# Two-stream two-layer transformer with gated mixers, Fourier branch and modulated feed-forward blocks

A Trainium2 kernel in Tile, and a series of changes to it. Each change is traced through the code, then its result is given.

The kernel runs two `mix1`/`ffn1` layers and then two layers of `ffn2s`, `mix2` and a final feed-forward block, over streams `xs` and `cs` kept on chip. Each product made by `mm3` is three TensorE matmuls on operands split in a high and a low part; ScalarE makes the high part and VectorE the low one, in `parts`. `ffn2s` forms all but its first `NU` pairs of up-projections from seven block products over tiles that `sums` prepares, collects them as `g` tiles chunk by chunk, and multiplies them down in the `dn` loop. Modulation columns come from the queue `self.mods`: `mod_step` loads a weight tile of tag `wm` at `s == 0` and reads it once for each stream that the queue lists for that column. Tiles of one tag share a fixed number of slots, so the order of first writes and last reads of each tag decides what may run, with `issue_after` adding order on an engine.

## The kernel

This version passes the check below. Parts that the changes do not touch are left out, as marked.

~~~python
import math
from contextlib import ExitStack
import numpy as np
import concourse.bass as bass
import concourse.tile as tile
from concourse import mybir
from concourse.masks import make_identity
F32 = mybir.dt.float32
F32R = mybir.dt.float32r
BF16 = mybir.dt.bfloat16
AF = mybir.ActivationFunctionType
ALU = mybir.AluOpType
AX = mybir.AxisListType
P = 128
D = 1024
KD = 8
T = 256
DFF = 2816
KF = DFF // P
HF = KF // 2
LAYERS = 2
NU = 2
CHUNKS = ((0, 8), (8, 15), (15, 22))
EPS = 1e-6
NEG = -1e30
ATT_SCALE = 96.0 ** -0.5
_C1 = {}
_C2 = {}
def _columns(table, widths):
    o = 0
    for name, n in widths:
        table[name] = (o, n)
        o += n
    return o
# ... lines 35 to 37 left out
NF = 176
# ... lines 39 to 41 left out
def _cols(v):
    return v.reshape(-1, P).T
def _wtiles(w, cols):
    k, n = w.shape
    return w.reshape(k // P, P, n // cols, cols).transpose(2, 1, 0, 3)
def _qk_gain(g, rope):
    a = np.array(g, np.float32)
    if rope:
        a[:16] = 1.0
    return np.concatenate([a, a])
def host_arrays(inp):
# ... lines 53 to 67 left out
    def ups(wu):
        pairs = wu.reshape(LAYERS, D, 2, KF, P).transpose(0, 1, 3, 2, 4).reshape(LAYERS, D, 2 * DFF)
        return np.stack([_wtiles(pairs[l], P) for l in range(LAYERS)])
    def downs(wd):
        return wd.reshape(LAYERS, 2, HF, P, KD, P).transpose(0, 1, 4, 3, 2, 5)
    o["w1u"] = ups(f["w_up"])
    o["w1d"] = downs(f["w_down"])
    def downs2(wd):
        return wd.reshape(LAYERS, KF, P, KD, P).transpose(0, 3, 2, 1, 4)
    o["w2u1"], o["w2d1"] = ups(f["ffn1_w_in_2"]), downs2(f["ffn1_w_out_2"])
    o["w2u2"], o["w2d2"] = ups(f["ffn2_w_in_2"]), downs2(f["ffn2_w_out_2"])
    o["wm"] = f["w_mod_2"].reshape(LAYERS, D, 72, P).transpose(0, 2, 3, 1)
    kr = 1664 + np.arange(32)
    krs = 1664 + (np.arange(32) ^ 8)
# ... lines 82 to 97 left out
    def put(t, table, name, l, v):
        s, n = table[name]
        t[l, :, s:s + n] = v
# ... lines 101 to 170 left out
class Net:
    def __init__(self, tc, ctx, aps, out):
        self.tc, self.nc, self.ctx, self.a, self.out = tc, tc.nc, ctx, aps, out
        pool = lambda name, bufs=1, **kw: ctx.enter_context(tc.tile_pool(name=name, bufs=bufs, **kw))
# ... lines 175 to 183 left out
    def nm(self, s):
        self.nid += 1
        return f"{self.phase}{s}{self.nid}"
    def t(self, tag, shape, bufs, dt=F32, pool=None):
        return (pool or self.big).tile(shape, dt, tag=tag, bufs=bufs, name=self.nm(tag))
    def ps(self, tag="ps", bufs=4):
        return self.psum.tile([P, 512], F32, tag=tag, bufs=bufs, name=self.nm(tag))
    def psc(self):
        return self.ps("sc", 2)
    def ptp(self):
        return self.ps("tp", 2)
    def f1(self):
        return self.t("f1", [P, 256], 4)
    def nq(self):
        return self.t("nq", [P, 256], 2)
    def f2(self):
        if self.p_second:
            return self.t("f2", [P, 512], 3, pool=self.p_second)
        return self.t("f2", [P, 512], 4, pool=self.p_first)
    def r4(self, *shape, more=False):
        if more:
            x = self.t("r4b", [P, 1028], 8, F32R, pool=self.p_second)
        else:
            x = self.t("r4", [P, 1028], 15, F32R)
        n = 1
        for v in shape:
            n *= v
        x = x[:, :n]
        if shape:
            names = "abcd"[:len(shape)]
            x = x.rearrange(f"p ({' '.join(names)}) -> p {' '.join(names)}",
                            **{n: s for n, s in zip(names[1:], shape[1:])})
        return x
    def raw(self, src):
        a, b = src.shape[1:]
        x = self.t("raw", [P, 1024], 4)[:, :a * b].rearrange("p (a b) -> p a b", a=a)
        self.nc.sync.dma_start(x, src)
        return x
    def weights(self, src, raw=None):
        a, b = src.shape[1:]
        x = self.raw(src) if raw is None else raw
        hi = self.t("whi", [P, 1024], 4, F32R)[:, :a * b].rearrange("p (a b) -> p a b", a=a)
        lo = self.t("wlo", [P, 1024], 4, F32R)[:, :a * b].rearrange("p (a b) -> p a b", a=a)
        if self.hold == 0:
            with self.tc.issue_after(self.root[0].ins), self.tc.issue_after(self.root[1].ins):
                self.split = self.parts(hi, lo, x)[1]
        else:
            self.split = self.parts(hi, lo, x)[1]
        self.hold -= 1
        return hi, lo
    def weights_half(self, src):
        x = self.raw(src)
        w = self.t("wm", [P, D], 2, F32R).rearrange("p (h a b) -> p h a b", h=2, a=4)
        self.parts(w[:, 0], w[:, 1], x)
        return w[:, 0], w[:, 1]
    def parts(self, hi, lo, src):
        act = self.nc.scalar.copy(hi, src)
        return act, self.nc.vector.tensor_tensor(lo, src, hi, ALU.subtract)
    def mm3(self, ps, L, R, st, sp, skip=False):
        mm = self.nc.tensor.matmul
        mm(ps, L[0], R[0], start=st, stop=False, skip_group_check=skip)
        mm(ps, L[0], R[1], start=False, stop=False, skip_group_check=skip)
        mm(ps, L[1], R[0], start=False, stop=sp, skip_group_check=skip)
# ... lines 247 to 259 left out
    def norm_fin(self, st, w=256, f=1.0):
        nc = self.nc
        ps = self.ptp()[:, :w]
        nc.tensor.matmul(ps, self.ones, st["S"], start=True, stop=False)
        nc.tensor.matmul(ps, self.ones, st["q"], start=False, stop=True)
        return self.rsqrt(ps, w, f)
# ... lines 266 to 279 left out
    def setup(self):
        nc, c = self.nc, self.const
        self.ident = c.tile([P, P], F32, name="ident")
        make_identity(nc, self.ident)
        self.ones = c.tile([P, P], F32, name="ones")
        nc.vector.memset(self.ones, 1.0 / D)
        self.eps_sq = c.tile([P, 1], F32, name="eps_sq")
        nc.vector.memset(self.eps_sq, 1.0 / EPS ** 2)
        self.eps = c.tile([P, 1], F32, name="eps")
        nc.scalar.activation(self.eps, self.eps_sq, AF.Abs_reciprocal_sqrt)
        self.xs = c.tile([P, KD, T], F32, name="xs")
        gx = c.tile([P, 32], F32, name="gx")
# ... lines 292 to 322 left out
        self.M = [[[c.tile([P, 24], F32, name=f"M{l}{s}{i}") for i in range(3)] for s in range(2)] for l in range(LAYERS)]
        self.A, self.B, self.G = {}, {}, {}
    def setup_later(self):
# ... lines 326 to 329 left out
        self.pf = c.tile([P, LAYERS, NF], F32, name="pf")
        nc.sync.dma_start(self.pf, p1[:, :, 0:NF])
        self.p2 = c.tile([P, LAYERS, N2], F32, name="p2")
        nc.sync.dma_start(self.p2, self.a["p2"].rearrange("l p n -> p l n"))
        self.cond = c.tile([P, 2, D], F32, name="cond")
# ... lines 335 to 352 left out
    def ctx_root(self):
        st = {}
        for i in range(2):
            x = self.raw(self.a["cT"][:, 4 * i:4 * i + 4, :])
            for j in range(4):
                self.norm_add(st, 4 * i + j, KD, x[:, j, :])
        self.Rc = self.t("Rc", [P, T], 1, pool=self.const)
        self.nc.vector.tensor_copy(self.Rc, self.norm_fin(st))
    def warm(self, after):
        x = self.t("warm", [P, 1], 2, pool=self.const)
        with self.tc.issue_after(after.ins):
            self.nc.scalar.activation(x, self.eps_sq, AF.Abs_reciprocal_sqrt)
        self.eps = x
    def c1(self, l, name, i, n=1):
        o = _C1[name][0] + i
        return self.pf[:, l, o:o + n] if o < NF else self.p1[:, l, o - NF:o - NF + n]
    def c2(self, l, name, i, n=1):
        o, _ = _C2[name]
        return self.p2[:, l, o + i:o + i + n]
    def queue_mods(self):
        for l in range(LAYERS):
            for step in range(3):
                for j in range(24):
                    for s in range(1 if l == 1 and 24 * step + j >= 40 else 2):
                        self.mods.append((l, step, j, s))
    def mod_step(self, n, upto=(LAYERS,)):
        nc = self.nc
        with self.tc.issue_after(self.split.ins):
            while n and self.mods and self.mods[0] < upto:
                n -= 1
                l, step, j, s = self.mods.pop(0)
                if s == 0:
                    self.wm = self.t("wm", [P, D], 2)
                    nc.sync.dma_start(self.wm, self.a["wm"][l, 24 * step + j])
                junk = self.t("junk", [P, D], 1, BF16)
                nc.vector.scalar_tensor_tensor(junk, self.wm, 1.0, self.cond[:, s, :], ALU.mult, ALU.mult,
                                               accum_out=self.M[l][s][step][:, j:j + 1])
    def mod_in(self, l, step):
# ... lines 391 to 393 left out
        for s in range(2):
# ... lines 395 to 397 left out
            M = self.M[l][s][step]
            nc.vector.tensor_tensor(self.BB[:, :, s], M[:, 0:8], self.c2(l, "b_mod", 24 * step, 8), ALU.add)
            A = self.t("MA", [P, 8], 4, pool=self.p_second)
# ... lines 401 to 403 left out
    def mod_out(self, l, step):
        nc = self.nc
        self.mod_step(999, (l, step, 24))
        for s in range(2):
            if s == 1 and l == 1 and step >= 1:
                continue
            G = self.t("MG", [P, 8], 4, pool=self.p_second)
# ... lines 411 to 413 left out
            self.G[s] = G
    def mod_gate(self, l, step, d):
        self.mod_step(999, (l, step, 17 + d))
        if d == 0:
            for s in range(2):
                self.G[s] = self.t("MG", [P, 8], 4, pool=self.p_second)
        for s in range(2):
            self.nc.vector.tensor_scalar(self.G[s][:, d:d + 1], self.M[l][s][step][:, 16 + d:17 + d],
                                         self.c2(l, "b_mod", 24 * step + 16 + d), 0.5, ALU.add, ALU.mult)
    def h1(self, gain, R):
        nc = self.nc
        for k in range(KD):
            if k % 2 == 0:
                pair = self.r4(2, 2, T)
            f = self.f1()
            nc.vector.scalar_tensor_tensor(f, self.xs[:, k, :], gain[:, k:k + 1], R, ALU.mult, ALU.mult)
            self.parts(pair[:, k % 2, 0, :], pair[:, k % 2, 1, :], f)
            yield pair[:, k % 2, 0, :], pair[:, k % 2, 1, :]
    def add_x(self, st, d, ps, f=1.0):
        last = self.nc.vector.scalar_tensor_tensor(self.xs[:, d, :], ps, f, self.xs[:, d, :], ALU.mult, ALU.add)
        self.norm_add(st, d, KD, self.xs[:, d, :])
        if self.gain is not None:
            self.gained(d)
        return last
# ... lines 438 to 447 left out
    def mix1(self, l, R):
# ... lines 449 to 465 left out
        QK = [[self.t("gt", [P, 4 * T], 4, pool=big)[:, :n].rearrange("p (a b) -> p a b", b=64) for n in (1024, 384)]
              for _ in range(2)]
        V = [self.t("V1", [P, 640], 2, pool=big) for _ in range(2)]
# ... lines 469 to 507 left out
        for c in range(4):
# ... lines 509 to 513 left out
            for q in range(4):
                W = first[q] if q < len(first) else self.weights(a["w1q"][l, c, q])
# ... lines 516 to 555 left out
        Y = {}
# ... lines 557 to 567 left out
        def work(k):
            if 0 <= k < len(heads):
                next(heads[k])
        def more(n):
            for _ in range(n):
                if fill:
                    fill.pop(0)()
                if conv:
                    with self.tc.issue_after(self.split.ins):
                        next(conv, None)
# ... lines 578 to 614 left out
    def load_next(self):
        self.first = [self.weights(x) for x in self.next]
    def norm_end(self, st, cols=False):
        self.hold = 0
        R = self.norm_fin(st)
        if cols:
            root = self.root
            self.cols = self.token_root(st)
            self.root = root
        return R
    def token_root(self, st):
        nc = self.nc
        ps = self.ptp()[:, :2]
        for tt in range(2):
            c = slice(tt * P, tt * P + P)
            nc.tensor.matmul(ps[:, tt:tt + 1], st["S"][:, c], self.ones[:, 0:1], start=True, stop=False)
            nc.tensor.matmul(ps[:, tt:tt + 1], st["q"][:, c], self.ones[:, 0:1], start=False, stop=True)
        return self.rsqrt(ps, 2)
    def times(self, src, h, n=T, bank=None):
        W = src if isinstance(src, tuple) else self.weights(src)
        ps = (bank or self.ps)()[:, :n]
        for k in range(KD):
            self.mm3(ps, (W[0][:, k, :], W[1][:, k, :]), h[k], k == 0, k == KD - 1)
        return ps
# ... lines 639 to 655 left out
    def conv(self, l, us, Y):
# ... lines 657 to 687 left out
        R = self.rsqrt(ps, T, 4.0)
# ... lines 689 to 704 left out
    def heads1(self):
        yt = self.r4(2, 2, T)
        return [(yt[:, j, 0, :], yt[:, j, 1, :]) for j in range(2)], yt
    def attend1(self, l, kind, p, qkT, V, yt):
# ... lines 709 to 752 left out
        PT = self.t("r4", [P, 1028], 15)[:, :1024].rearrange("p (a b c) -> p a b c", a=2, b=2)
# ... lines 754 to 766 left out
        if swa:
            dst = slice(64 * p, 64 * p + 64)
            for e in range(2):
                self.parts(yt[dst, e, 0, :], yt[dst, e, 1, :], py[rows[e], :])
        else:
            self.parts(yt[:, p, 0, :], yt[:, p, 1, :], py)
        yield
    def values(self, py, V, PT):
        n = len(V)
        for kt in range(n):
            for e in range(2):
                d = slice(64 * e, 64 * e + 64)
                self.nc.tensor.matmul(py[d, :], V[kt][:, d], PT[e][kt], start=kt == 0, stop=kt == n - 1)
    def gates(self, l, n, h):
        nc = self.nc
        def unit(d):
            self.phase = f"g{n}"
            if d % 4 == 0:
                self.gt[n, d // 4] = self.t("gt", [P, 4 * T], 4, pool=self.p_first).rearrange("p (a b) -> p a b", a=4)
            ps = self.times(self.a["w1g"][l, 8 * n + d], h)
            nc.scalar.activation(self.gt[n, d // 4][:, d % 4, :], ps, AF.Tanh, scale=0.5,
                                 bias=self.g["hb", l][:, 8 * n + d:8 * n + d + 1])
        return [lambda d=d: unit(d) for d in range(KD)]
    def branch(self, l, n, Y, mixed):
        nc = self.nc
        W = {}
        def unit(c, j):
# ... lines 794 to 805 left out
            else:
                tmp = self.f2().rearrange("p (a b) -> p a b", a=2)
                nc.vector.scalar_tensor_tensor(tmp, gt, 1.0, ps, ALU.add, ALU.mult)
                nc.vector.tensor_tensor(m, m, tmp, ALU.add)
        return [lambda c=c, j=j: unit(c, j) for c in range(2) for j in range(2)]
    def ffn1(self, l, R):
        nc, a = self.nc, self.a
# ... lines 813 to 816 left out
        W = self.weights(a["w1u"][l, 2])
        h = list(self.h1(self.g["g_ffn", l], R))
        self.phase = "up"
        g = []
        for j in range(KF):
            if j % 2 == 0:
                pair = self.r4(2, 2, T)
            us = []
            for i in range(2):
                if j:
                    ps = self.times(W if 2 * j + i == 2 else a["w1u"][l, 2 * j + i], h)
                else:
                    ps = self.f1()
                    nc.vector.tensor_tensor(ps, first[i], R, ALU.mult)
                if l == 1 and j % 3 == 2 and i == 0:
                    self.mod_step(1, (0, 0, 16))
                c = KF * i + j
                u = self.f1()
                nc.scalar.activation(u, ps, AF.Identity, bias=self.c1(l, "fb", c), scale=self.c1(l, "fw", 44 + c))
                nc.vector.scalar_tensor_tensor(u[:, 1:T], ps[:, 0:T - 1], self.c1(l, "fw", c), u[:, 1:T],
                                               ALU.mult, ALU.add)
                nc.vector.scalar_tensor_tensor(u[:, 0:T - 1], ps[:, 1:T], self.c1(l, "fw", 88 + c), u[:, 0:T - 1],
                                               ALU.mult, ALU.add)
                us.append(u)
            s = self.f1()
            act = nc.scalar.activation(s, us[0], AF.Silu)
            if l == 0 and j == 8:
                with self.tc.issue_after(act.ins):
                    nc.scalar.activation(self.cond, self.cond, AF.Silu)
            nc.vector.tensor_tensor(s, s, us[1], ALU.mult)
            self.parts(pair[:, j % 2, 0, :], pair[:, j % 2, 1, :], s)
            g.append((pair[:, j % 2, 0, :], pair[:, j % 2, 1, :]))
        st = {}
        self.phase = "dn"
        for d in range(KD):
            if l == 1 and d == 5:
                self.mod_in(0, 0)
                for k in range(5):
                    self.ahead(0, k, 0)
            ps = self.ps()[:, :T]
            for half in range(2):
                for k0, k1 in ((0, 6), (6, 11)):
                    W = self.weights(a["w1d"][l, half, d, :, k0:k1, :])
                    if k0 == 0 and (l == 0 or d < 4):
                        self.mod_step(1, (0, 0, 16))
                    if l == 1 and d in (5, 6):
                        k = 4 * (d - 5) + 2 * half + (k0 > 0)
                        with self.tc.issue_after(self.split.ins):
                            self.ahead(1, k, 0)
                    for k in range(k0, k1):
                        kk = half * HF + k
                        self.mm3(ps, (W[0][:, k - k0, :], W[1][:, k - k0, :]), g[kk], kk == 0, kk == KF - 1)
            if d == KD - 1:
                self.load_next()
            self.add_x(st, d, ps)
            if l == 1 and d >= 5:
                self.ahead(0, d, 0)
            if d == 5:
                self.warm(st["sq"])
        return self.norm_end(st, l == 0)
    def h2(self, s, R, x, k):
        nc = self.nc
        X = (self.xs, self.cs)[s]
        c = slice(s * T, s * T + T)
        f = self.f1()
        nc.vector.scalar_tensor_tensor(f, X[:, k, :], self.A[s][:, k:k + 1], R, ALU.mult, ALU.mult)
        b = self.B[s][:, k:k + 1]
        nc.scalar.activation(x[:, 0, c], f, AF.Identity, bias=b)
        nc.vector.scalar_tensor_tensor(x[:, 1, c], f, b, x[:, 0, c], ALU.add, ALU.subtract)
    def streams(self, Rs, ss, xs, third):
        for s in ss:
            for k in range(KD):
                if k == 5 and s == 0:
                    W = self.weights(third)
                self.h2(s, Rs[s], xs[k], k)
        return W
    def ahead(self, s, d, n4):
        nc = self.nc
        if d == 0 and s == 0:
            self.pre2 = {}
        if d not in self.pre2:
            x = self.r4(1028, more=d >= n4)
            self.pre2[d] = [[x[:, o:o + n] for o in (b, b + n)] for b, n in ((0, T + 2), (516, T))]
        if s == 0:
            b = [y[:, T:T + 2] for y in self.pre2[d][0]]
            self.parts(b[0], b[1], self.BB[:, d, :])
        x = [y[:, 0:T] for y in self.pre2[d][s]]
        X = (self.xs, self.cs)[s][:, d, :]
        a = self.A[s][:, d:d + 1]
        nc.scalar.activation(x[0], X, AF.Copy, scale=a)
        nc.vector.scalar_tensor_tensor(x[1], X, a, x[0], ALU.mult, ALU.subtract)
    def firsts(self, ns, more=()):
        Ws = self.first + list(more)
        pairs = []
        for j in range(len(Ws) // 2):
            pss = [self.psc() if j % 2 else self.ps() for _ in range(2)]
            pc = self.ps() if ns == 2 else None
            pss = [x[:, 0:T + 2] for x in pss] + [pc[:, i * T:i * T + T] for i in range(2) if ns == 2]
            pairs.append(pss)
            W = [w if isinstance(w, tuple) else None for w in Ws[2 * j:2 * j + 2]]
            for s, i in [(s, i) for s in range(ns) for i in range(2)] if j == 0 else [(s, i) for i in range(2) for s in range(ns)]:
                if W[i] is None:
                    W[i] = self.weights(Ws[2 * j + i])
                for k in range(KD):
                    self.mm3(pss[2 * s + i], (W[i][0][:, k, :], W[i][1][:, k, :]), self.pre2[k][s], k == 0, k == KD - 1)
        return pairs
    def rooted(self, outs, pss, Rs):
        nc = self.nc
        b = self.t("bs", [P, 4], 2, pool=self.p_second)
        for i in range(2):
            nc.vector.tensor_copy(b[:, 2 * i:2 * i + 2], pss[i][:, T:T + 2])
        for s, R in enumerate(Rs):
            for i in range(2):
                nc.vector.tensor_tensor(outs[i][:, s * T:s * T + T], pss[2 * s + i][:, 0:T], R, ALU.mult)
        return b
    def first_two(self, h):
        W = self.first
        pss = [self.ps()[:, :T] for _ in W]
        for k in range(KD):
            for w, ps in zip(W, pss):
                self.mm3(ps, (w[0][:, k, :], w[1][:, k, :]), h[k], k == 0, k == KD - 1)
        return pss
    def gated_add(self, s, d, ps):
        X = (self.xs, self.cs)[s]
        return self.nc.vector.scalar_tensor_tensor(X[:, d, :], ps, self.G[s][:, d:d + 1], X[:, d, :],
                                                   ALU.mult, ALU.add)
    def sums(self, Rs, more):
        nc = self.nc
        X = (self.xs, self.cs)
        self.B7 = {n: [] for n in ("x1", "x2", "c2", "t1", "t2", "t3", "t4")}
        tiles = (self.r4(1024, more=m) for m in more)
        def h(out, s, k):
            nc.vector.scalar_tensor_tensor(out, X[s][:, k, :], self.A[s][:, k:k + 1], Rs[s], ALU.mult, ALU.mult)
            nc.scalar.activation(out, out, AF.Identity, bias=self.B[s][:, k:k + 1])
        def two(f, a, b):
            x = next(tiles).rearrange("p (a b) -> p a b", a=2)
            self.parts(x[:, 0], x[:, 1], f)
            self.B7[a].append((x[:, 0, :T], x[:, 1, :T]))
            self.B7[b].append((x[:, 0, T:], x[:, 1, T:]))
        for k in range(4):
            c1, t3 = self.f1(), self.f1()
            f, f1 = self.f2(), self.f2()
            h(c1, 1, k)
            h(f[:, T:], 1, k + 4)
            nc.vector.tensor_tensor(t3, f[:, T:], c1, ALU.subtract)
            h(f1[:, :T], 0, k)
            nc.vector.tensor_tensor(f1[:, T:], f1[:, :T], c1, ALU.subtract)
            two(f1, "x1", "t1")
            nc.vector.scalar_tensor_tensor(f[:, :T], f1[:, T:], -1.0, f[:, T:], ALU.mult, ALU.subtract)
            two(f, "t2", "c2")
            f1 = self.f2()
            h(f1[:, :T], 0, k + 4)
            nc.vector.scalar_tensor_tensor(f1[:, T:], f[:, :T], -1.0, f1[:, :T], ALU.mult, ALU.subtract)
            two(f1, "x2", "t4")
            if k % 2 == 0:
                y = next(tiles).rearrange("p (a b) -> p a b", a=4)
            o = 2 * (k % 2)
            self.parts(y[:, o], y[:, o + 1], t3)
            self.B7["t3"].append((y[:, o], y[:, o + 1]))
    def seven(self, gate, up):
        nc = self.nc
        r1, r2 = self.raw(gate), self.raw(up)
        h = slice(0, 4), slice(4, 8)
        s = self.t("es", [P, 1024], 2, pool=self.p_second).rearrange("p (a b) -> p a b", a=8)
        W = {}
        def split(x, a, b=None):
            n = x.shape[1]
            hi, lo = [self.t(t, [P, 1024], 4, F32R)[:, :n * P].rearrange("p (a b) -> p a b", a=n)
                      for t in ("whi", "wlo")]
            self.split = self.parts(hi, lo, x)[1]
            W[a] = hi[:, h[0]], lo[:, h[0]]
            if b:
                W[b] = hi[:, h[1]], lo[:, h[1]]
        add = lambda o, a, b: nc.vector.tensor_tensor(o, a, b, ALU.add)
        split(r1, "11", "12")
        nc.sync.dma_start(s[:, h[1]], up[:, h[0]])
        nc.gpsimd.dma_start(s[:, h[1]], up[:, h[1]], accum_op=ALU.add)
        nc.gpsimd.dma_start(r2[:, h[0]], gate[:, h[0]], accum_op=ALU.add)
        add(s[:, h[0]], s[:, h[1]], r1[:, h[0]])
        split(s, "s2", "s1")
        split(r2, "s3", "22")
        add(r1[:, h[1]], s[:, h[0]], r1[:, h[1]])
        split(r1[:, h[1]], "s4")
        return W
    def product(self, ps, W, B, st, sp):
        for k in range(4):
            self.mm3(ps, (W[0][:, k, :], W[1][:, k, :]), self.B7[B][k], st and k == 0, sp and k == 3, True)
    def begin(self, gate, up):
        nc = self.nc
        u = {"W": self.seven(gate, up)}
        W = u["W"]
        u["r1"] = r1 = self.ps()[:, :T]
        self.product(r1, W["11"], "x1", True, False)
        m1 = self.f1()
        nc.scalar.copy(m1, r1)
        r2 = self.ps()[:, :T]
        self.product(r2, W["12"], "x2", True, True)
        u["y"] = self.f2()
        nc.vector.tensor_tensor(u["y"][:, :T], m1, r2, ALU.add)
        nc.scalar.activation(u["y"][:, :T], u["y"][:, :T], AF.Silu)
        return u
    def middle(self, u, between):
        nc = self.nc
        W, r1 = u["W"], u["r1"]
        self.product(r1, W["s2"], "t2", False, False)
        u["u2"] = self.f1()
        nc.scalar.copy(u["u2"], r1)
        between()
        u["r3"] = r3 = self.psc()[:, :T]
        self.product(r3, W["s1"], "t1", True, False)
        self.product(r1, W["s3"], "t3", False, False)
        u["u3"] = self.f1()
        nc.scalar.copy(u["u3"], r1)
        nc.vector.tensor_tensor(u["u3"], u["u3"], r3, ALU.add)
    def ends(self, u, out):
        nc = self.nc
        W, r1, r3, y = u["W"], u["r1"], u["r3"], u["y"]
        def first():
            self.product(r1, W["22"], "t4", False, True)
            nc.vector.scalar_tensor_tensor(y[:, :T], r1, -1.0, y[:, :T], ALU.mult, ALU.mult)
        def second():
            self.product(r3, W["s4"], "c2", False, True)
            c = y[:, T:]
            nc.vector.tensor_tensor(c, u["u2"], r3, ALU.add)
            nc.scalar.activation(c, c, AF.Silu)
            nc.vector.scalar_tensor_tensor(c, u["u3"], -1.0, c, ALU.mult, ALU.mult)
            self.parts(out[0], out[1], y)
        return [first, second]
    def ffn2s(self, l, step, Rs, tmore, gmore, n4):
        nc, a = self.nc, self.a
        wu, wd = ("w2u1", "w2d1") if step == 0 else ("w2u2", "w2d2")
        X = (self.xs, self.cs)
        self.phase = "f"
        first = self.firsts(2, [a[wu][l, i] for i in range(2, 2 * NU)])
        self.phase = "t"
        self.sums(Rs, tmore)
        out = [{}, {}]
        Rs_in, Rs = Rs, []
        for n, (j0, j1) in enumerate(CHUNKS):
            g, todo = [], []
            self.phase = "up"
            for jj, j in enumerate(range(j0, j1)):
                if j < NU:
                    s, s2 = self.f2(), self.f2()
                    bs = self.rooted((s, s2), first[j], Rs_in)
                    for i in range(2):
                        c = slice(i * T, i * T + T)
                        nc.scalar.activation(s[:, c], s[:, c], AF.Silu, bias=bs[:, i:i + 1])
                        nc.vector.scalar_tensor_tensor(s[:, c], s2[:, c], bs[:, 2 + i:3 + i], s[:, c],
                                                       ALU.add, ALU.mult)
                    x = self.r4(2, 512, more=gmore(jj))
                    self.parts(x[:, 0], x[:, 1], s)
                    g.append((x[:, 0], x[:, 1]))
                    continue
                u = self.begin(a[wu][l, 2 * j], a[wu][l, 2 * j + 1])
                if n or jj >= 6:
                    self.mod_step(1)
                if todo:
                    todo.pop(0)()
                self.middle(u, todo.pop(0) if todo else lambda: None)
                x = self.r4(2, 512, more=gmore(jj))
                g.append((x[:, 0], x[:, 1]))
                todo = self.ends(u, g[-1])
            for f in todo:
                f()
            if n == 2:
                self.mod_in(*((l, 1) if step == 0 else (1, 0)))
            self.phase = "dn"
            for d in range(KD):
                ps = self.ps()
                W = self.weights(a[wd][l, d, :, j0:j1, :])
                if n == 0:
                    self.mod_gate(l, step, d)
                elif n == 1:
                    self.mod_step(2)
                elif d < 5:
                    self.mod_step(1)
                if n == 2 and d == KD - 1:
                    self.load_next()
                for ss in ([[0], [1]] if n == 2 and d == KD - 1 else [[0, 1]]):
                    c = slice(ss[0] * T, (ss[-1] + 1) * T)
                    for k in range(j1 - j0):
                        self.mm3(ps[:, c], (W[0][:, k, :], W[1][:, k, :]), [x[:, c] for x in g[k]],
                                 k == 0, k == j1 - j0 - 1)
                    for s in ss:
                        self.gated_add(s, d, ps[:, s * T:s * T + T])
                        if n == 2:
                            self.norm_add(out[s], d, KD, X[s][:, d, :])
                            self.ahead(s, d, n4)
                            if d == KD - 1:
                                Rs.append(self.norm_end(out[s]))
                if n == 2 and d == 5:
                    self.warm(out[0]["sq"])
        return Rs
    def ffn2(self, l, step, R, nh, ng):
        nc, a = self.nc, self.a
        wu, wd = "w2u2", "w2d2"
        nu = 3
        self.phase = "e"
        first = self.firsts(1, [a[wu][l, i] for i in range(2, 2 * nu)])
        xs = [self.r4(2, 512, more=k >= nh) for k in range(KD)]
        W = self.streams([R], (0,), xs, a[wu][l, 2 * nu])
        h = [(x[:, 0, :T], x[:, 1, :T]) for x in xs]
        out = {}
        for half in range(2):
            g = []
            for jj in range(HF):
                j = half * HF + jj
                if j >= nu:
                    pss = []
                    for i in range(2):
                        pss.append(self.times(W if 2 * j + i == 2 * nu else a[wu][l, 2 * j + i], h))
                        self.mod_step(1)
                s = self.f2()[:, :T]
                if j >= nu:
                    nc.scalar.activation(s, pss[0], AF.Silu)
                    nc.vector.tensor_tensor(s, s, pss[1], ALU.mult)
                else:
                    s2 = self.f2()[:, :T]
                    bs = self.rooted((s, s2), first[j], [R])
                    nc.scalar.activation(s, s, AF.Silu, bias=bs[:, 0:1])
                    nc.vector.scalar_tensor_tensor(s, s2, bs[:, 2:3], s, ALU.add, ALU.mult)
                x = self.r4(2, 512, more=jj >= ng)
                self.parts(x[:, 0, :T], x[:, 1, :T], s)
                g.append((x[:, 0, :T], x[:, 1, :T]))
            if half == 0:
                self.mod_out(l, step)
            for d in range(KD):
                ps = self.ps()[:, :T]
                Ws = []
                for k0, k1 in ((0, 6), (6, 11)):
                    Ws.append((k0, k1, self.weights(a[wd][l, d, :, half * HF + k0:half * HF + k1, :])))
                for k0, k1, W in Ws:
                    for k in range(k0, k1):
                        self.mm3(ps, (W[0][:, k - k0, :], W[1][:, k - k0, :]), g[k], k == 0, k == HF - 1)
                if half == 1 and d:
                    self.turn(d - 1)
                self.gated_add(0, d, ps)
                if half == 1:
                    self.norm_add(out, d, KD, self.xs[:, d, :])
                if half == 1 and d == 5:
                    self.warm(out["sq"])
        self.finish(out)
# ... lines 1160 to 1168 left out
    def finish(self, st):
        nc = self.nc
        R = self.token_root(st)
# ... lines 1172 to 1181 left out
    def lat_sq(self, pss, w):
        st = {}
        for i, ps in enumerate(pss):
            self.norm_add(st, i, len(pss), ps, w)
        return st
    def lat(self, st, pss, g, w):
        nc = self.nc
        n = len(pss)
        R = self.norm_fin(st, w, KD / n)
# ... lines 1191 to 1198 left out
    def mix2(self, l, Rs):
# ... lines 1200 to 1202 left out
        NQ = qs * T
# ... lines 1204 to 1209 left out
        W = self.streams(Rs, (0, 1), xs, a["w2i"][l, 2])
        h = [(x[:, 0, :], x[:, 1, :]) for x in xs]
        def proj(c, widths):
            pss = []
            for i, n in enumerate(widths):
                pss.append(self.times(a["w2i"][l, 2 * c + i], [[x[:, :n] for x in y] for y in h], n))
                self.mod_step(1 if c < 4 else 2, (l, 2, 16))
            return pss
# ... lines 1218 to 1233 left out
        K = [self.r4(2, 512, more=True) for _ in range(2)]
# ... lines 1235 to 1240 left out
        F = []
# ... lines 1242 to 1249 left out
        for j in range(2):
            pc, px = proj(4 + j, (NQ, NQ))
            cx = self.f2()[:, :NQ]
            nc.scalar.copy(cx, px)
            u = self.f2()[:, :NQ]
            nc.vector.tensor_tensor(u, pc, cx, ALU.mult)
            y = self.f2()[:, :NQ]
            w = lambda t: self.c2(l, "cw", 2 * t + j)
            nc.vector.tensor_scalar(y, u, w(1), None, ALU.mult)
            for s in range(qs):
# ... lines 1260 to 1262 left out
                nc.vector.scalar_tensor_tensor(y[:, o:o + T - 1], u[:, o + 1:o + T], w(2), y[:, o:o + T - 1],
                                               ALU.mult, ALU.add)
            us.append(y)
        cvs = []
        for j, ps in enumerate(proj(6, (NQ, NQ))):
            nc.vector.tensor_tensor(us[j], us[j], ps, ALU.mult)
            x = self.r4(2, 512)
            self.parts(x[:, 0, :NQ], x[:, 1, :NQ], us[j])
            cvs.append((x[:, 0, :NQ], x[:, 1, :NQ]))
        FO = self.fourier(F, qs, dd, dn)
        self.phase = "v"
        Wv = self.weights(a["w2kv"][l, 1])
        V = []
        for tt in range(4):
# ... lines 1277 to 1280 left out
            if tt % 2 == 0:
                x = f32("r4", 15)
            V.append(x[:, 512 * (tt % 2):512 * (tt % 2) + 512])
            nc.scalar.copy(V[tt], ps)
        self.phase = "hd"
        PTs = {}
        att = [self.r4(2, 512, more=p < 2) for p in range(4)]
        Q = {}
        W = {}
        def head(hd):
# ... lines 1291 to 1298 left out
            x = K[e]
            self.parts(x[0:64, 0, :], x[0:64, 1, :], W["p"][64 * e:64 * e + 64, :])
            ps = self.ps()[:, :NQ]
            for k in range(3):
                c = slice(e * P, e * P + P)
                self.mm3(ps, (W["q"][0][:, k, c], W["q"][1][:, k, c]), qn[k], k == 0, k == 2)
            f = self.f2()[:, :NQ]
            nc.vector.tensor_tensor(f, ps, rope[:, 0, :NQ], ALU.mult)
            q = self.r4(2, 512, more=True)
            self.parts(q[:, 0, :NQ], q[:, 1, :NQ], f)
            Q[hd] = q
        self.mod_out(l, 1)
        M = FO + cvs + [(x[:, 0, :NQ], x[:, 1, :NQ]) for x in att]
        X = (self.xs, self.cs)
        def fill(d):
            self.phase = "wa"
            if not 0 <= d < KD:
                return
            W = self.weights_half(a["w2o"][l, d, :, 0:4])
            self.mod_step(1, (l, 2, 16))
            ps = self.ps()[:, :NQ]
            for k in range(4):
                self.mm3(ps, (W[0][:, k, :], W[1][:, k, :]), M[k], k == 0, k == 3)
            for s in range(qs):
                self.gated_add(s, d, ps[:, s * T:s * T + T])
        gx = [self.attend2(0, h, Q, K, V, att, PTs) for h in range(8)]
        gc = [self.attend2(1, h, Q, K, V, att, PTs) for h in range(8)] if qs == 2 else []
        def step(g, k):
            if 0 <= k < len(g):
                next(g[k])
        for slot in range(8 + 3):
            self.phase = "hd"
# ... lines 1331 to 1341 left out
        st = [{} for _ in range(qs)]
        Rs = []
        for d in range(KD):
            W = self.weights(a["w2o"][l, d, :, 4:8])
# ... lines 1346 to 1353 left out
            else:
                self.load_next()
                ps = self.ps()
                for s in range(qs):
# ... lines 1358 to 1362 left out
                    self.ahead(s, d, 2)
                    Rs.append(self.norm_end(st[s]))
            if d == 5:
                self.warm(st[0]["sq"])
        return Rs
    def dft(self):
        dd = self.t("es", [P, 1024], 2, F32R, pool=self.p_second)[:, :512].rearrange("p (a b) -> p a b", a=2)
        f = self.f1()
        self.nc.sync.dma_start(f, self.a["dft"][:, 0:256])
        self.parts(dd[:, 0], dd[:, 1], f)
        dn = [self.t("wm", [P, D], 2, F32R).rearrange("p (a b) -> p a b", a=2) for _ in range(2)]
        self.parts(dn[0], dn[1], self.raw(self.a["dft"][:, 256:1280].rearrange("p (a b) -> p a b", a=2)))
        return dd, dn
    def fourier(self, F, qs, dd, dn):
        Z = {}
        for s in range(qs):
            for tt in range(2):
                c = slice(s * T + tt * P, s * T + tt * P + P)
                ps = self.ps()
                for j in range(2):
                    self.mm3(ps[:, j * 256:j * 256 + 256], (F[j][0][:, c], F[j][1][:, c]),
                             (dd[:, 0], dd[:, 1]), True, True)
                z = self.r4(2, 512)
                self.parts(z[:, 0], z[:, 1], ps)
# ... lines 1387 to 1404 left out
    def attend2(self, s, hd, Q, Ks, V, att, PTs):
# ... lines 1406 to 1439 left out
        if s == 0:
            PT = self.t("wlo" if e else "whi", [P, 1024], 4).rearrange("p (a b) -> p a b", a=4)
            for qt in range(2):
                pt = self.ptp().rearrange("p (a b) -> p a b", b=P)
                for kt in range(nk):
                    nc.tensor.transpose(pt[:, kt, :], es[qt][:, kt * P:kt * P + P], self.ident)
                if qt == 0:
                    nc.scalar.copy(PT[:, :, qt * P:qt * P + P], pt)
                else:
                    nc.vector.tensor_copy(PT[:, :, qt * P:qt * P + P], pt)
        else:
            if e == 0:
                PTs["c"] = self.t("r4", [P, 1028], 15)[:, :1024].rearrange("p (a b c) -> p a b c", a=2, b=2)
            PT = PTs["c"][:, e]
            pt = self.ptp().rearrange("p (a b) -> p a b", a=2)
            for qt in range(2):
                for kt in range(nk):
                    nc.tensor.transpose(pt[:, kt, qt * P:qt * P + P], es[qt][:, kt * P:kt * P + P], self.ident)
            nc.scalar.copy(PT, pt)
        PTs[s, hd] = PT
        yield
        if e:
# ... lines 1462 to 1465 left out
            o = slice(s * T, s * T + T)
            self.parts(att[p][:, 0, o], att[p][:, 1, o], py)
        yield
    def run(self):
        self.body()
    def body(self):
# ... lines 1472 to 1474 left out
        with tc.tile_pool(name="first", bufs=1) as big:
            self.p_first = big
            st = {}
            for d in range(KD):
                self.norm_add(st, d, KD, self.xs[:, d, :])
            q0 = lambda l: [a["w1q"][l, 0, q] for q in range(2)]
            two = lambda w, l: [a[w][l, i] for i in range(2)]
            self.early = [self.weights(a["w1q"][0, 1, q]) for q in range(2)]
            R = self.norm_end(st, True)
            self.next = two("w1u", 0)
            R = self.mix1(0, R)
            self.next = q0(1)
            R = self.ffn1(0, R)
            self.next = two("w1u", 1)
            R = self.mix1(1, R)
        with tc.tile_pool(name="second", bufs=1) as big:
            self.p_second = big
            self.cs = big.tile([P, KD, T], F32, name="cs")
            nc.sync.dma_start(self.cs, a["cT"])
            self.next = two("w2u1", 0)
            R = self.ffn1(1, R)
            Rs = [R, self.Rc]
            for l in range(LAYERS):
                self.next = two("w2i", l)
                if l == 0:
                    Rs = self.ffn2s(l, 0, Rs, [False] * 14, lambda jj: jj > 0, 8)
                else:
                    Rs = self.ffn2s(l, 0, Rs, [i >= 7 for i in range(14)], lambda jj: jj == 0, 8)
                self.next = two("w2u2", l)
                Rs = self.mix2(l, Rs)
                if l == 0:
                    self.next = two("w2u1", 1)
                    Rs = self.ffn2s(l, 2, Rs, [False] * 14, lambda jj: True, 8)
                else:
                    self.next = None
                    self.ffn2(l, 2, Rs[0], 8, 7)
def build(arrays):
    import concourse.bacc as bacc
    nc = bacc.Bacc("TRN2", target_bir_lowering=False, num_devices=1)
    aps = {}
    for name, v in arrays.items():
        aps[name] = nc.dram_tensor(f"in_{name}", v.shape, mybir.dt.from_np(v.dtype), kind="ExternalInput").ap()
    out = nc.dram_tensor("out_y", (T, D), F32, kind="ExternalOutput").ap()
    with tile.TileContext(nc) as tc, ExitStack() as ctx:
        Net(tc, ctx, aps, out).run()
    return nc
def kernel(**inputs):
    from concourse.bass_utils import run_bass_kernel_spmd
    arrays = host_arrays(inputs)
    nc = build(arrays)
    r = run_bass_kernel_spmd(nc, [{f"in_{k}": v for k, v in arrays.items()}], core_ids=[0])
    y = r.results[0]["out_y"]
    return y[None]
~~~

## The check

Each version is built for the chip and then run in the instruction-level simulator with its race detector on. The run must end, and the outputs must be finite and agree with the reference within bounds. A version can fail by a data race (a PSUM bank conflict among them), a semaphore race, a deadlock, NaN or inf, wrong values, a read of memory that it has not written, or a refusal by the build. The simulator fills memory that was never written with NaN and refuses most reads of bytes that still belong to an earlier tile. Tile gives a tile its slot at its first write; tiles of one tag take their slots in the order in which the code first writes them, while other ready work may be reordered; a deadlock over slots is found when the kernel is built.

## Change 1, to the kernel above

~~~diff
--- before.py
+++ after.py
@@ -19,7 +19,7 @@
 KF = DFF // P
 HF = KF // 2
 LAYERS = 2
-NU = 2
+NU = 3
 CHUNKS = ((0, 8), (8, 15), (15, 22))
 EPS = 1e-6
 NEG = -1e30
@@ -828,8 +828,8 @@
                 else:
                     ps = self.f1()
                     nc.vector.tensor_tensor(ps, first[i], R, ALU.mult)
-                if l == 1 and j % 3 == 2 and i == 0:
-                    self.mod_step(1, (0, 0, 16))
+                if i == 0 and (j % 2 if l == 1 else j > 9):
+                    self.mod_step(1, (0, 0, 24))
                 c = KF * i + j
                 u = self.f1()
                 nc.scalar.activation(u, ps, AF.Identity, bias=self.c1(l, "fb", c), scale=self.c1(l, "fw", 44 + c))
@@ -858,7 +858,7 @@
                 for k0, k1 in ((0, 6), (6, 11)):
                     W = self.weights(a["w1d"][l, half, d, :, k0:k1, :])
                     if k0 == 0 and (l == 0 or d < 4):
-                        self.mod_step(1, (0, 0, 16))
+                        self.mod_step(1, (0, 0, 24))
                     if l == 1 and d in (5, 6):
                         k = 4 * (d - 5) + 2 * half + (k0 > 0)
                         with self.tc.issue_after(self.split.ins):
@@ -945,34 +945,37 @@
         X = (self.xs, self.cs)
         self.B7 = {n: [] for n in ("x1", "x2", "c2", "t1", "t2", "t3", "t4")}
         tiles = (self.r4(1024, more=m) for m in more)
-        def h(out, s, k):
-            nc.vector.scalar_tensor_tensor(out, X[s][:, k, :], self.A[s][:, k:k + 1], Rs[s], ALU.mult, ALU.mult)
-            nc.scalar.activation(out, out, AF.Identity, bias=self.B[s][:, k:k + 1])
-        def two(f, a, b):
-            x = next(tiles).rearrange("p (a b) -> p a b", a=2)
+        def h(f, s, k):
+            for i in range(2):
+                nc.scalar.activation(f[:, i, :], X[s][:, k + i, :], AF.Copy, scale=self.A[s][:, k + i:k + i + 1])
+            nc.vector.tensor_tensor(f, f, Rs[s].unsqueeze(1).to_broadcast([P, 2, T]), ALU.mult)
+            for i in range(2):
+                nc.scalar.activation(f[:, i, :], f[:, i, :], AF.Identity, bias=self.B[s][:, k + i:k + i + 1])
+        def two(name, f):
+            x = next(tiles).rearrange("p (h a b) -> p h a b", h=2, a=2)
             self.parts(x[:, 0], x[:, 1], f)
-            self.B7[a].append((x[:, 0, :T], x[:, 1, :T]))
-            self.B7[b].append((x[:, 0, T:], x[:, 1, T:]))
-        for k in range(4):
-            c1, t3 = self.f1(), self.f1()
-            f, f1 = self.f2(), self.f2()
-            h(c1, 1, k)
-            h(f[:, T:], 1, k + 4)
-            nc.vector.tensor_tensor(t3, f[:, T:], c1, ALU.subtract)
-            h(f1[:, :T], 0, k)
-            nc.vector.tensor_tensor(f1[:, T:], f1[:, :T], c1, ALU.subtract)
-            two(f1, "x1", "t1")
-            nc.vector.scalar_tensor_tensor(f[:, :T], f1[:, T:], -1.0, f[:, T:], ALU.mult, ALU.subtract)
-            two(f, "t2", "c2")
-            f1 = self.f2()
-            h(f1[:, :T], 0, k + 4)
-            nc.vector.scalar_tensor_tensor(f1[:, T:], f[:, :T], -1.0, f1[:, :T], ALU.mult, ALU.subtract)
-            two(f1, "x2", "t4")
-            if k % 2 == 0:
-                y = next(tiles).rearrange("p (a b) -> p a b", a=4)
-            o = 2 * (k % 2)
-            self.parts(y[:, o], y[:, o + 1], t3)
-            self.B7["t3"].append((y[:, o], y[:, o + 1]))
+            self.B7[name] += [(x[:, 0, i, :], x[:, 1, i, :]) for i in range(2)]
+        xf = [self.t("wm", [P, D], 2).rearrange("p (a b) -> p a b", a=4) for _ in range(2)]
+        for k in (0, 2):
+            for i in range(2):
+                h(xf[i][:, k:k + 2], 0, 4 * i + k)
+                two(("x1", "x2")[i], xf[i][:, k:k + 2])
+        for k in (0, 2):
+            c = self.t("es", [P, 1024], 2, pool=self.p_second).rearrange("p (h a b) -> p h a b", h=2, a=2)
+            c1, c2 = c[:, 0], c[:, 1]
+            for i in range(2):
+                h(c[:, i], 1, 4 * i + k)
+            t = self.f2().rearrange("p (a b) -> p a b", a=2)
+            x1, x2 = [f[:, k:k + 2] for f in xf]
+            nc.vector.tensor_tensor(t, x1, c1, ALU.subtract)
+            two("t1", t)
+            nc.vector.scalar_tensor_tensor(t, t, -1.0, c2, ALU.mult, ALU.subtract)
+            two("t2", t)
+            nc.vector.tensor_tensor(c1, c2, c1, ALU.subtract)
+            two("t3", c1)
+            two("c2", c2)
+            nc.vector.scalar_tensor_tensor(c2, t, -1.0, x2, ALU.mult, ALU.subtract)
+            two("t4", c2)
     def seven(self, gate, up):
         nc = self.nc
         r1, r2 = self.raw(gate), self.raw(up)
@@ -1069,8 +1072,7 @@
                     g.append((x[:, 0], x[:, 1]))
                     continue
                 u = self.begin(a[wu][l, 2 * j], a[wu][l, 2 * j + 1])
-                if n or jj >= 6:
-                    self.mod_step(1)
+                self.mod_step(1 + (n > 0 and jj % 2))
                 if todo:
                     todo.pop(0)()
                 self.middle(u, todo.pop(0) if todo else lambda: None)
@@ -1089,7 +1091,7 @@
                     self.mod_gate(l, step, d)
                 elif n == 1:
                     self.mod_step(2)
-                elif d < 5:
+                elif d < 6:
                     self.mod_step(1)
                 if n == 2 and d == KD - 1:
                     self.load_next()
@@ -1315,7 +1317,6 @@
             if not 0 <= d < KD:
                 return
             W = self.weights_half(a["w2o"][l, d, :, 0:4])
-            self.mod_step(1, (l, 2, 16))
             ps = self.ps()[:, :NQ]
             for k in range(4):
                 self.mm3(ps, (W[0][:, k, :], W[1][:, k, :]), M[k], k == 0, k == 3)
@@ -1504,7 +1505,7 @@
                 Rs = self.mix2(l, Rs)
                 if l == 0:
                     self.next = two("w2u1", 1)
-                    Rs = self.ffn2s(l, 2, Rs, [False] * 14, lambda jj: True, 8)
+                    Rs = self.ffn2s(l, 2, Rs, [i == 13 for i in range(14)], lambda jj: jj < 7, 8)
                 else:
                     self.next = None
                     self.ffn2(l, 2, Rs[0], 8, 7)
~~~

The change raises `NU` to three, rebuilds `sums` around two `wm` tiles and `es` tiles, reschedules `mod_step` calls, and moves one `sums` tile to `r4b` and one `g` tile to `r4`. Two things are to be checked: whether no `self.wm` tile still awaits its `s == 1` read when `sums` takes both `wm` slots, and whether the third pair in `firsts` obtains its `ps` banks without a circular wait.

`sums` now opens with two tiles of tag `wm`, which has 2 slots; `mod_step` loads `self.wm` at `s == 0` and reads it again at `s == 1`. The printed calls of `ffn1` pop 12 (`j > 9`) and 16 (down loop) entries, then 11 (odd `j`) and 8 (`d < 4`): 47. Entry (0, 0, 23, 1) is next. Column 23's tile keeps one slot, `xf[0]` takes the other, `xf[1]` waits.

The next `mod_step` follows the first `begin`, issued after `self.split`, the `s4` split of `seven`, which needs an `es` tile. Both `es` slots hold a `c` of `sums`, and each `c` ends with the `t4` line, which reads `x2` in `xf[1]`. So `xf[1]` waits for the read, the read for `s4`, `s4` for `es`, and `es` for `xf[1]`.

In `firsts`, pairs 0 and 1 fill four `ps` banks; pair 2 needs `rooted` to empty pair 0. `rooted` needs two of three `f2` slots, yet two `t` tiles also wait for `xf[1]`. That wait hangs on the same circle.

Verdict: it deadlocks.

Result: the version deadlocked.

~~~text
DeadlockException: Deadlock detected!
Tile upes1911_11380 (needed by I-11385, InstDMACopy from kernel.py::995) is waiting for a slot of tag 'es' of pool 'second' (bufs=2); all of that tag's slots are held by tes1883_11266, tes1890_11297.
Tile twm1878_11233 (needed by I-11242, InstActivation from kernel.py::950) is waiting for a slot of tag 'wm' of pool 'big' (bufs=2); all of that tag's slots are held by dnwm1772_10396, twm1877_11232.
Tile upf21898_11329 (needed by I-11334, InstTensorTensor from kernel.py::930) is waiting for a slot of tag 'f2' of pool 'second' (bufs=3); all of that tag's slots are held by tf21884_11277, tf21891_11308, upf21897_11328.
[cut]
~~~

## Change 2, to the kernel above

~~~diff
--- before.py
+++ after.py
@@ -1069,8 +1069,7 @@
                     g.append((x[:, 0], x[:, 1]))
                     continue
                 u = self.begin(a[wu][l, 2 * j], a[wu][l, 2 * j + 1])
-                if n or jj >= 6:
-                    self.mod_step(1)
+                self.mod_step(1 + (n > 0 and jj % 2))
                 if todo:
                     todo.pop(0)()
                 self.middle(u, todo.pop(0) if todo else lambda: None)
~~~

The change makes `ffn2s` call `mod_step` after every `begin`, with two steps on odd `jj` in the later chunks. Two things are to be checked: whether every column of `self.M` is written before `mod_in`, `mod_gate` or `mod_out` reads it, and whether no `self.wm` tile still awaits its `s == 1` read when `dft` takes both `wm` slots.

`mod_gate` and `mod_out` call `self.mod_step(999, ...)` up to the columns they read. After chunk 0 of the three `ffn2s` calls, `mod_gate` at `d == 7` has brought the popped entries to at least 48, 144 and 192. Chunk 1 adds 10 + 16 and chunk 2 adds 10, so `mod_in` there finds 84, 180 and 228; sixteen columns of its step end at 80, 176 and 224. The edit removes no pop, so every other reader finds at least as many columns written.

Layer 0 enters `mix2` with 84 + 5 = 89 popped, and column 20 of step 1 owes its `s == 1` read. If `dft` meets that, `dn[0]` takes the free slot and `dn[1]` waits. `proj(4 + j, (NQ, NQ))` precedes `fourier`, and its `mod_step` bound `(l, 2, 16)` admits the entry. The read waits for earlier `mod_step` reads, which share `junk`, and for a weight split, which uses `raw`, `whi` and `wlo`; `dft` holds one `raw` of four. The slot comes free.

Layer 1 enters with at least 233 popped. From 224 on entries have `s == 0` only, so no tile is half read.

Verdict: it passes the check.

Result: the version passed the check.

## Change 3, on top of change 2

~~~diff
--- before.py
+++ after.py
@@ -19,7 +19,7 @@
 KF = DFF // P
 HF = KF // 2
 LAYERS = 2
-NU = 2
+NU = 3
 CHUNKS = ((0, 8), (8, 15), (15, 22))
 EPS = 1e-6
 NEG = -1e30
@@ -828,8 +828,8 @@
                 else:
                     ps = self.f1()
                     nc.vector.tensor_tensor(ps, first[i], R, ALU.mult)
-                if l == 1 and j % 3 == 2 and i == 0:
-                    self.mod_step(1, (0, 0, 16))
+                if i == 0 and (j % 2 if l == 1 else j > 9):
+                    self.mod_step(1, (0, 0, 24))
                 c = KF * i + j
                 u = self.f1()
                 nc.scalar.activation(u, ps, AF.Identity, bias=self.c1(l, "fb", c), scale=self.c1(l, "fw", 44 + c))
@@ -858,7 +858,7 @@
                 for k0, k1 in ((0, 6), (6, 11)):
                     W = self.weights(a["w1d"][l, half, d, :, k0:k1, :])
                     if k0 == 0 and (l == 0 or d < 4):
-                        self.mod_step(1, (0, 0, 16))
+                        self.mod_step(1, (0, 0, 24))
                     if l == 1 and d in (5, 6):
                         k = 4 * (d - 5) + 2 * half + (k0 > 0)
                         with self.tc.issue_after(self.split.ins):
@@ -945,34 +945,37 @@
         X = (self.xs, self.cs)
         self.B7 = {n: [] for n in ("x1", "x2", "c2", "t1", "t2", "t3", "t4")}
         tiles = (self.r4(1024, more=m) for m in more)
-        def h(out, s, k):
-            nc.vector.scalar_tensor_tensor(out, X[s][:, k, :], self.A[s][:, k:k + 1], Rs[s], ALU.mult, ALU.mult)
-            nc.scalar.activation(out, out, AF.Identity, bias=self.B[s][:, k:k + 1])
-        def two(f, a, b):
-            x = next(tiles).rearrange("p (a b) -> p a b", a=2)
+        def h(f, s, k):
+            for i in range(2):
+                nc.scalar.activation(f[:, i, :], X[s][:, k + i, :], AF.Copy, scale=self.A[s][:, k + i:k + i + 1])
+            nc.vector.tensor_tensor(f, f, Rs[s].unsqueeze(1).to_broadcast([P, 2, T]), ALU.mult)
+            for i in range(2):
+                nc.scalar.activation(f[:, i, :], f[:, i, :], AF.Identity, bias=self.B[s][:, k + i:k + i + 1])
+        def two(name, f):
+            x = next(tiles).rearrange("p (h a b) -> p h a b", h=2, a=2)
             self.parts(x[:, 0], x[:, 1], f)
-            self.B7[a].append((x[:, 0, :T], x[:, 1, :T]))
-            self.B7[b].append((x[:, 0, T:], x[:, 1, T:]))
-        for k in range(4):
-            c1, t3 = self.f1(), self.f1()
-            f, f1 = self.f2(), self.f2()
-            h(c1, 1, k)
-            h(f[:, T:], 1, k + 4)
-            nc.vector.tensor_tensor(t3, f[:, T:], c1, ALU.subtract)
-            h(f1[:, :T], 0, k)
-            nc.vector.tensor_tensor(f1[:, T:], f1[:, :T], c1, ALU.subtract)
-            two(f1, "x1", "t1")
-            nc.vector.scalar_tensor_tensor(f[:, :T], f1[:, T:], -1.0, f[:, T:], ALU.mult, ALU.subtract)
-            two(f, "t2", "c2")
-            f1 = self.f2()
-            h(f1[:, :T], 0, k + 4)
-            nc.vector.scalar_tensor_tensor(f1[:, T:], f[:, :T], -1.0, f1[:, :T], ALU.mult, ALU.subtract)
-            two(f1, "x2", "t4")
-            if k % 2 == 0:
-                y = next(tiles).rearrange("p (a b) -> p a b", a=4)
-            o = 2 * (k % 2)
-            self.parts(y[:, o], y[:, o + 1], t3)
-            self.B7["t3"].append((y[:, o], y[:, o + 1]))
+            self.B7[name] += [(x[:, 0, i, :], x[:, 1, i, :]) for i in range(2)]
+        xf = [self.t("wm", [P, D], 2).rearrange("p (a b) -> p a b", a=4) for _ in range(2)]
+        for k in (0, 2):
+            for i in range(2):
+                h(xf[i][:, k:k + 2], 0, 4 * i + k)
+                two(("x1", "x2")[i], xf[i][:, k:k + 2])
+        for k in (0, 2):
+            c = self.t("es", [P, 1024], 2, pool=self.p_second).rearrange("p (h a b) -> p h a b", h=2, a=2)
+            c1, c2 = c[:, 0], c[:, 1]
+            for i in range(2):
+                h(c[:, i], 1, 4 * i + k)
+            t = self.f2().rearrange("p (a b) -> p a b", a=2)
+            x1, x2 = [f[:, k:k + 2] for f in xf]
+            nc.vector.tensor_tensor(t, x1, c1, ALU.subtract)
+            two("t1", t)
+            nc.vector.scalar_tensor_tensor(t, t, -1.0, c2, ALU.mult, ALU.subtract)
+            two("t2", t)
+            nc.vector.tensor_tensor(c1, c2, c1, ALU.subtract)
+            two("t3", c1)
+            two("c2", c2)
+            nc.vector.scalar_tensor_tensor(c2, t, -1.0, x2, ALU.mult, ALU.subtract)
+            two("t4", c2)
     def seven(self, gate, up):
         nc = self.nc
         r1, r2 = self.raw(gate), self.raw(up)
@@ -1048,6 +1051,8 @@
         X = (self.xs, self.cs)
         self.phase = "f"
         first = self.firsts(2, [a[wu][l, i] for i in range(2, 2 * NU)])
+        if self.mods and self.mods[0][3]:
+            self.mod_step(1)
         self.phase = "t"
         self.sums(Rs, tmore)
         out = [{}, {}]
@@ -1088,7 +1093,7 @@
                     self.mod_gate(l, step, d)
                 elif n == 1:
                     self.mod_step(2)
-                elif d < 5:
+                elif d < 6:
                     self.mod_step(1)
                 if n == 2 and d == KD - 1:
                     self.load_next()
@@ -1314,7 +1319,6 @@
             if not 0 <= d < KD:
                 return
             W = self.weights_half(a["w2o"][l, d, :, 0:4])
-            self.mod_step(1, (l, 2, 16))
             ps = self.ps()[:, :NQ]
             for k in range(4):
                 self.mm3(ps, (W[0][:, k, :], W[1][:, k, :]), M[k], k == 0, k == 3)
@@ -1503,7 +1507,7 @@
                 Rs = self.mix2(l, Rs)
                 if l == 0:
                     self.next = two("w2u1", 1)
-                    Rs = self.ffn2s(l, 2, Rs, [False] * 14, lambda jj: True, 8)
+                    Rs = self.ffn2s(l, 2, Rs, [i == 13 for i in range(14)], lambda jj: True, 8)
                 else:
                     self.next = None
                     self.ffn2(l, 2, Rs[0], 8, 7)
~~~

The change raises `NU` to three, rebuilds `sums` around `wm` and `es` tiles behind a conditional `mod_step(1)`, reschedules other steps, and moves one `sums` tile to `r4b`. Two things are to be checked: whether every `self.wm` reader precedes the `sums` tiles that take both `wm` slots, and whether that `sums` tile and the first chunk's `g` tiles fit together in eight `r4b` slots.

Entries with `s == 0` and `s == 1` are neighbours in `self.mods`, so `self.mods[0][3]` is 1 exactly while a `self.wm` tile is half read. The added line then makes that read ahead of `sums`; on first entry 12 + 16 + 11 + 8 = 47 popped entries become 48. The read is issued after the last weight split of `firsts`, whose `whi` slot comes free with pair 0's matmuls, so it needs nothing from `sums`. Both `wm` slots open.

`[i == 13 for i in range(14)]` puts the last `sums` tile, `t4` of `k == 2`, in `r4b`, and `ends` reads it up to `j == 21`. `lambda jj: True` adds all eight `g` tiles of chunk 0. That is nine tiles for eight slots.

So `g[7]` waits for one of `g[0]` to `g[6]`, each read until `d == 7` of the down loop. Every `d` needs `g[7]` at its last `k` and keeps its `whi` tile until then. Four `whi` slots hold `d` 0 to 3, `d == 4` gets none, and later chunks' weights stand behind it. No slot of `r4b` is released.

Verdict: it deadlocks.

Result: the version deadlocked.

~~~text
DeadlockException: Deadlock detected!
Tile upes3195_18711 (needed by I-18716, InstDMACopy from kernel.py::995) is waiting for a slot of tag 'es' of pool 'second' (bufs=2); all of that tag's slots are held by upes3152_18471, upes3173_18575.
Tile dnwhi3124_18306 (needed by I-18308, InstTensorCopy from kernel.py::240) is waiting for a slot of tag 'whi' of pool 'big' (bufs=4); all of that tag's slots are held by dnwhi3102_18156, dnwhi3108_18193, dnwhi3112_18228, dnwhi3117_18265.
Tile upr4b3099_18122 (needed by I-18151, InstTensorCopy from kernel.py::240) is waiting for a slot of tag 'r4b' of pool 'second' (bufs=8); all of that tag's slots are held by tr4b2984_17436, upr4b2988_17452, upr4b2992_17468, upr4b2996_17484, upr4b3017_17590, upr4b3037_17722, upr4b3058_17856, upr4b3078_17988.
[cut]
~~~

## Change 4, to the kernel above

~~~diff
--- before.py
+++ after.py
@@ -1504,7 +1504,7 @@
                 Rs = self.mix2(l, Rs)
                 if l == 0:
                     self.next = two("w2u1", 1)
-                    Rs = self.ffn2s(l, 2, Rs, [False] * 14, lambda jj: True, 8)
+                    Rs = self.ffn2s(l, 2, Rs, [i == 13 for i in range(14)], lambda jj: jj < 7, 8)
                 else:
                     self.next = None
                     self.ffn2(l, 2, Rs[0], 8, 7)
~~~

The change moves the last `sums` tile of layer 0's second `ffn2s` to `r4b` and the eighth `g` tile of its chunk 0 to `r4`. Two things are to be checked: whether the `r4b` tiles live together, those of `pre2` included, fit in eight slots, and whether the thirteen remaining `sums` tiles, the eighth `g` tile and the `pre2` tiles fit in fifteen `r4` slots as their lifetimes overlap.

With `NU = 2`, `firsts` takes three `ps` banks for pair 0, then two `sc` and one `ps` for pair 1: four `ps` tiles for four slots. Its matmuls, the last readers of `pre2`, therefore finish without anything from `sums` or `rooted`. The printed `self.ahead(s, d, 2)` puts `pre2` tiles with `d >= 2` in `r4b`, six of them. With the last `sums` tile and `g[0]` that makes eight. The six then leave; `jj < 7` allows seven `g` tiles, and 7 + 1 is eight. Chunks 1 and 2 have seven `jj` each, so again eight.

`r4` holds 13 `sums` tiles and `pre2` tiles 0 and 1, which is 15. `g[7]` takes a slot that those two leave, making 14, and is read out by chunk 0's down loop, which needs nothing of chunk 1.

In chunk 2 `ahead` runs with `n4 = 8` and wants eight `r4` slots. The last products on `sums` tiles run in `for f in todo:` before that down loop and wait for no `ahead`, so 13 slots come free for it.

Verdict: it passes the check.

Result: the version passed the check.

## Change 5, on top of change 2

~~~diff
--- before.py
+++ after.py
@@ -19,7 +19,7 @@
 KF = DFF // P
 HF = KF // 2
 LAYERS = 2
-NU = 2
+NU = 3
 CHUNKS = ((0, 8), (8, 15), (15, 22))
 EPS = 1e-6
 NEG = -1e30
@@ -828,8 +828,8 @@
                 else:
                     ps = self.f1()
                     nc.vector.tensor_tensor(ps, first[i], R, ALU.mult)
-                if l == 1 and j % 3 == 2 and i == 0:
-                    self.mod_step(1, (0, 0, 16))
+                if i == 0 and (j % 2 if l == 1 else j > 9):
+                    self.mod_step(1, (0, 0, 24))
                 c = KF * i + j
                 u = self.f1()
                 nc.scalar.activation(u, ps, AF.Identity, bias=self.c1(l, "fb", c), scale=self.c1(l, "fw", 44 + c))
@@ -858,7 +858,7 @@
                 for k0, k1 in ((0, 6), (6, 11)):
                     W = self.weights(a["w1d"][l, half, d, :, k0:k1, :])
                     if k0 == 0 and (l == 0 or d < 4):
-                        self.mod_step(1, (0, 0, 16))
+                        self.mod_step(1, (0, 0, 24))
                     if l == 1 and d in (5, 6):
                         k = 4 * (d - 5) + 2 * half + (k0 > 0)
                         with self.tc.issue_after(self.split.ins):
@@ -945,34 +945,34 @@
         X = (self.xs, self.cs)
         self.B7 = {n: [] for n in ("x1", "x2", "c2", "t1", "t2", "t3", "t4")}
         tiles = (self.r4(1024, more=m) for m in more)
-        def h(out, s, k):
-            nc.vector.scalar_tensor_tensor(out, X[s][:, k, :], self.A[s][:, k:k + 1], Rs[s], ALU.mult, ALU.mult)
-            nc.scalar.activation(out, out, AF.Identity, bias=self.B[s][:, k:k + 1])
-        def two(f, a, b):
-            x = next(tiles).rearrange("p (a b) -> p a b", a=2)
+        def h(s, k):
+            f = self.f2().rearrange("p (a b) -> p a b", a=2)
+            for i in range(2):
+                nc.scalar.activation(f[:, i, :], X[s][:, k + 4 * i, :], AF.Copy, scale=self.A[s][:, k + 4 * i:k + 4 * i + 1])
+            nc.vector.tensor_tensor(f, f, Rs[s].unsqueeze(1).to_broadcast([P, 2, T]), ALU.mult)
+            for i in range(2):
+                nc.scalar.activation(f[:, i, :], f[:, i, :], AF.Identity, bias=self.B[s][:, k + 4 * i:k + 4 * i + 1])
+            return f
+        def two(f, *names):
+            x = next(tiles).rearrange("p (h a b) -> p h a b", h=2, a=2)
             self.parts(x[:, 0], x[:, 1], f)
-            self.B7[a].append((x[:, 0, :T], x[:, 1, :T]))
-            self.B7[b].append((x[:, 0, T:], x[:, 1, T:]))
+            for i, n in enumerate(names):
+                self.B7[n].append((x[:, 0, i, :], x[:, 1, i, :]))
         for k in range(4):
-            c1, t3 = self.f1(), self.f1()
-            f, f1 = self.f2(), self.f2()
-            h(c1, 1, k)
-            h(f[:, T:], 1, k + 4)
-            nc.vector.tensor_tensor(t3, f[:, T:], c1, ALU.subtract)
-            h(f1[:, :T], 0, k)
-            nc.vector.tensor_tensor(f1[:, T:], f1[:, :T], c1, ALU.subtract)
-            two(f1, "x1", "t1")
-            nc.vector.scalar_tensor_tensor(f[:, :T], f1[:, T:], -1.0, f[:, T:], ALU.mult, ALU.subtract)
-            two(f, "t2", "c2")
-            f1 = self.f2()
-            h(f1[:, :T], 0, k + 4)
-            nc.vector.scalar_tensor_tensor(f1[:, T:], f[:, :T], -1.0, f1[:, :T], ALU.mult, ALU.subtract)
-            two(f1, "x2", "t4")
+            x, c = h(0, k), h(1, k)
+            two(x, "x1", "x2")
+            t = self.f2().rearrange("p (a b) -> p a b", a=2)
+            nc.vector.tensor_tensor(t[:, 0], x[:, 0], c[:, 0], ALU.subtract)
+            nc.vector.tensor_tensor(t[:, 1], c[:, 1], c[:, 0], ALU.subtract)
+            two(t, "t1", "t3")
+            nc.vector.scalar_tensor_tensor(c[:, 0], t[:, 0], -1.0, c[:, 1], ALU.mult, ALU.subtract)
+            two(c, "t2", "c2")
             if k % 2 == 0:
-                y = next(tiles).rearrange("p (a b) -> p a b", a=4)
-            o = 2 * (k % 2)
-            self.parts(y[:, o], y[:, o + 1], t3)
-            self.B7["t3"].append((y[:, o], y[:, o + 1]))
+                y = next(tiles).rearrange("p (a h b) -> p a h b", a=2, h=2)
+            t4 = self.f1()
+            nc.vector.scalar_tensor_tensor(t4, c[:, 0], -1.0, x[:, 1], ALU.mult, ALU.subtract)
+            self.parts(y[:, k % 2, 0], y[:, k % 2, 1], t4)
+            self.B7["t4"].append((y[:, k % 2, 0], y[:, k % 2, 1]))
     def seven(self, gate, up):
         nc = self.nc
         r1, r2 = self.raw(gate), self.raw(up)
@@ -1048,6 +1048,8 @@
         X = (self.xs, self.cs)
         self.phase = "f"
         first = self.firsts(2, [a[wu][l, i] for i in range(2, 2 * NU)])
+        if self.mods and self.mods[0][3]:
+            self.mod_step(1)
         self.phase = "t"
         self.sums(Rs, tmore)
         out = [{}, {}]
@@ -1084,11 +1086,11 @@
             for d in range(KD):
                 ps = self.ps()
                 W = self.weights(a[wd][l, d, :, j0:j1, :])
-                if n == 0:
-                    self.mod_gate(l, step, d)
-                elif n == 1:
+                if n < 2:
                     self.mod_step(2)
-                elif d < 5:
+                    if n == 0:
+                        self.mod_gate(l, step, d)
+                elif d < 6:
                     self.mod_step(1)
                 if n == 2 and d == KD - 1:
                     self.load_next()
@@ -1314,7 +1316,6 @@
             if not 0 <= d < KD:
                 return
             W = self.weights_half(a["w2o"][l, d, :, 0:4])
-            self.mod_step(1, (l, 2, 16))
             ps = self.ps()[:, :NQ]
             for k in range(4):
                 self.mm3(ps, (W[0][:, k, :], W[1][:, k, :]), M[k], k == 0, k == 3)
@@ -1503,7 +1504,7 @@
                 Rs = self.mix2(l, Rs)
                 if l == 0:
                     self.next = two("w2u1", 1)
-                    Rs = self.ffn2s(l, 2, Rs, [False] * 14, lambda jj: True, 8)
+                    Rs = self.ffn2s(l, 2, Rs, [i == 13 for i in range(14)], lambda jj: jj < 7, 8)
                 else:
                     self.next = None
                     self.ffn2(l, 2, Rs[0], 8, 7)
~~~

The change raises `NU` to three, rebuilds `sums` on paired `f2` tiles, reschedules `mod_step` calls, and redistributes tiles between `r4` and `r4b`. Two things are to be checked: whether the third pair in `firsts` gets `ps` banks from `rooted` without waiting on `sums` tiles that themselves wait for `pre2`, and whether no `self.wm` tile awaits its `s == 1` read when `dft` takes both `wm` slots.

Pairs 0 and 1 of `firsts` take 3 + 1 of the four `ps` slots; pair 2's three come from `rooted` on pair 0. `rooted` writes two `f2` tiles behind the twelve of `sums`, which need its 14 split tiles to finish. With `pre2` live, the first call has 14 tiles in `r4` and eight `pre2` in `r4b`. The second has 13 + 2 in `r4` and 1 + 6 in `r4b`; the third has 7 + 8 in `r4` and 7 in `r4b`. Slots are 15 and 8, so no `sums` tile waits for `pre2`. Chunk 0 of the second call then has 1 + 7 in `r4b` and 13 + 1 in `r4`.

Popped entries run 47 in `ffn1`, 48 before `sums`, then 5 + 16, 10 + 16 and 10 + 6: 111. Entry (0, 2, 7, 1) is open at `mix2`. `proj(3, (NQ, NQ))`, ahead of `dft`, pops that entry and (0, 2, 8, 0) under `(l, 2, 16)`; should `dn[1]` wait for column 8's tile, `proj(4 + j, (NQ, NQ))`, ahead of `fourier`, pops (0, 2, 8, 1) under the same bound; its read follows a weight split that takes no `wm`. Layer 1 enters with at least 192 + 42 popped, where entries have `s == 0` only.

Verdict: it passes the check.

Result: the version passed the check.
